# A change to a kernel

A Trainium2 kernel in raw Bass. Each change is traced through the code before it is run; then its result is given, and at the end why.

## The inputs

From the reference program:

~~~python
D_MODEL = 1024
BATCH = 1
SEQ = 1024
DEPTH = 1
DEC_BATCH = 1
DEC_SEQ = 64
PAST_LEN = 256
CHUNK = 64
Q_BLOCK = 128
N_FOX_HEADS = 16
FOX_HEAD_DIM = 64
FOX_WIDTH = N_FOX_HEADS * FOX_HEAD_DIM
N_RET_HEADS = 4
RET_KEY_DIM = 256
RET_VAL_DIM = 512
RET_QK_WIDTH = N_RET_HEADS * RET_KEY_DIM
RET_V_WIDTH = N_RET_HEADS * RET_VAL_DIM
MIX_WIDTH = FOX_WIDTH + RET_V_WIDTH
D_FF = 4 * D_MODEL
ROPE_BASE = 10000.0
EPS = 1e-6
B_FORGET_INIT = 3.0
IN_OFFSETS = (
    FOX_WIDTH,
    2 * FOX_WIDTH,
    3 * FOX_WIDTH,
    3 * FOX_WIDTH + N_FOX_HEADS,
    3 * FOX_WIDTH + N_FOX_HEADS + RET_QK_WIDTH,
    3 * FOX_WIDTH + N_FOX_HEADS + 2 * RET_QK_WIDTH,
    3 * FOX_WIDTH + N_FOX_HEADS + 2 * RET_QK_WIDTH + RET_V_WIDTH,
    3 * FOX_WIDTH + N_FOX_HEADS + 2 * RET_QK_WIDTH + 2 * RET_V_WIDTH,
    3 * FOX_WIDTH + N_FOX_HEADS + 2 * RET_QK_WIDTH + 2 * RET_V_WIDTH + D_MODEL,
)
kernel_name = "hybrid_fox_retention_stream_step"
_drawn_inputs = setup_inputs
def setup_inputs(seed: int = 0) -> dict:
    key = jax.random.key(seed)
    ks = jax.random.split(key, 20)
    nrm = jax.random.normal
    f32 = jnp.float32
    return {
        "x_prompt": nrm(ks[0], (BATCH, SEQ, D_MODEL), f32),
        "x_sample": nrm(ks[1], (DEC_BATCH, DEC_SEQ, D_MODEL), f32),
        "cache_fox_k": nrm(ks[2], (DEPTH, DEC_BATCH, PAST_LEN, N_FOX_HEADS, FOX_HEAD_DIM), f32),
        "cache_fox_v": nrm(ks[3], (DEPTH, DEC_BATCH, PAST_LEN, N_FOX_HEADS, FOX_HEAD_DIM), f32),
        "cache_fox_logf": jax.nn.log_sigmoid(B_FORGET_INIT + nrm(ks[4], (DEPTH, DEC_BATCH, PAST_LEN, N_FOX_HEADS), f32)),
        "state_ret": 0.25 * nrm(ks[5], (DEPTH, DEC_BATCH, N_RET_HEADS, RET_KEY_DIM, RET_VAL_DIM), f32),
        "g_attn": 1.0 + 0.01 * nrm(ks[6], (DEPTH, D_MODEL), f32),
        "w_in": nrm(ks[7], (DEPTH, D_MODEL, IN_WIDTH), f32) * (D_MODEL ** -0.5),
        "b_forget": B_FORGET_INIT + 0.1 * nrm(ks[8], (DEPTH, N_FOX_HEADS), f32),
        "g_ret_norm": 1.0 + 0.01 * nrm(ks[9], (DEPTH, RET_V_WIDTH), f32),
        "w_branch": jnp.concatenate([
            nrm(ks[10], (DEPTH, FOX_WIDTH, D_MODEL), f32) * (FOX_WIDTH ** -0.5),
            nrm(ks[11], (DEPTH, RET_V_WIDTH, D_MODEL), f32) * (RET_V_WIDTH ** -0.5)], axis=1),
        "w_out": nrm(ks[12], (DEPTH, D_MODEL, D_MODEL), f32) * (D_MODEL ** -0.5),
        "g_mlp": 1.0 + 0.01 * nrm(ks[13], (DEPTH, D_MODEL), f32),
        "w_up": nrm(ks[14], (DEPTH, D_MODEL, D_FF), f32) * (D_MODEL ** -0.5),
        "w_down": nrm(ks[15], (DEPTH, D_FF, D_MODEL), f32) * (D_FF ** -0.5),
        "g_final": 1.0 + 0.01 * nrm(ks[16], (D_MODEL,), f32),
    }
def setup_inputs(seed=0):
    import zlib
    import numpy as np
    out = dict(_drawn_inputs(seed))
    spreads = {}
    factors = {'cache_fox_logf': 39.176,
     'g_attn': 3.645,
     'g_ret_norm': 39.536,
     'g_mlp': 30.894,
     'g_final': 32.546,
     'cache_fox_k': 7.157,
     'cache_fox_v': 8.0}
    for name, (base, spread) in spreads.items():
        noise = np.random.default_rng([zlib.crc32(name.encode()), seed]).standard_normal(out[name].shape)
        drawn = base * np.exp(spread * noise) if base else spread * noise
        out[name] = __import__('jax').numpy.asarray(drawn.astype(out[name].dtype))
    for name, factor in factors.items():
        out[name] = (out[name] * factor).astype(out[name].dtype)
    return out
~~~

## The kernel

This version passes the check below. Parts that the changes do not touch are left out, as marked.

~~~python
from contextlib import ExitStack
import numpy as np
import concourse.bass as bass
from concourse import mybir
F32 = mybir.dt.float32
F32R = mybir.dt.float32r
ACT = mybir.ActivationFunctionType
ALU = mybir.AluOpType
AX = mybir.AxisListType.X
P = 128
D = 1024
DC = D // P
# ... lines 13 to 16 left out
TOKP = SEQ + P
TT = TOKP // P
# ... lines 19 to 21 left out
DF = 64
HR = 4
DK = 256
DV = 512
# ... lines 26 to 29 left out
KEYS = SEQ + PAST + P
S_KEY0 = SEQ
KT = KEYS // P
# ... lines 33 to 40 left out
    def sem(name):
        handles.append(nc.alloc_semaphore(name=f"{tag}_{name}"))
        return handles[-1]
# ... lines 44 to 57 left out
def rms_norm(nc, g, tag, x, load, gain, hi=None, lo=None, out=None):
    with ExitStack() as es:
        sb = lambda n, s, dt=F32: es.enter_context(nc.sbuf_tensor(f"{tag}_{n}", s, dt))
        sem = semaphores(nc, es, tag)
        gcol, sq, acc = sb("gcol", [P, DC]), sb("sq", [P, 2, TOK]), sb("acc", [P, TOK])
        rs, prod = sb("rs", [P, TOK]), sb("prod", [P, 2, TOK])
        loaded = [sem(f"loaded{c}") for c in range(DC)] if load is not None else None
        squared, summed = sem("squared"), sem("summed")
        total, logged, inverted = sem("total"), sem("logged"), sem("inverted")
        scaled, rounded, ready, stored = sem("scaled"), sem("rounded"), sem("gready"), [sem(f"stored{n}") for n in range(2)]
# ... lines 68 to 71 left out
        def _(sp):
# ... lines 73 to 76 left out
            if out is not None:
                for c in range(DC):
                    sp.wait_ge(scaled, c + 1)
# ... lines 80 to 83 left out
        def _(act):
# ... lines 85 to 95 left out
            nc.scalar.activation(rs[:], rs[:], ACT.Exp, scale=-0.5).then_inc(inverted, 1)
            if out is None:
                for c in range(DC):
                    act.wait_ge(scaled, c + 1)
                    nc.scalar.activation(hi[:, c, :], prod[:, c % 2, :], ACT.Copy).then_inc(rounded, 1)
        @block.gpsimd
        def _(pool):
            if out is None:
                for c in range(1, DC, 2):
                    pool.wait_ge(rounded, c + 1)
                    nc.gpsimd.tensor_tensor(lo[:, c, :], prod[:, c % 2, :], hi[:, c, :].bitcast(F32),
                                            ALU.subtract).then_inc(rest_odd, 1)
        @block.vector
        def _(dve):
# ... lines 110 to 116 left out
            dve.wait_ge(inverted, 1)
            dve.wait_ge(ready, 16)
            for c in range(DC):
# ... lines 120 to 125 left out
                nc.vector.scalar_tensor_tensor(prod[:, c % 2, :], x[:, c, :], gcol[:, c:c + 1], rs[:],
                                               ALU.mult, ALU.mult).then_inc(scaled, 1)
                if out is None and c % 2 == 0:
                    dve.wait_ge(rounded, c + 1)
                    nc.vector.tensor_tensor(lo[:, c, :], prod[:, c % 2, :], hi[:, c, :].bitcast(F32),
                                            ALU.subtract).then_inc(rest_even, 1)
# ... lines 132 to 138 left out
def values(nc, g, h_hi, h_lo):
    GROUP = 512
    with ExitStack() as es:
        sb = lambda n, s, dt=F32: es.enter_context(nc.sbuf_tensor(f"val_{n}", s, dt))
        sem = semaphores(nc, es, "val")
# ... lines 144 to 146 left out
        loaded, rounded, split = sem("loaded"), sem("rounded"), sem("split")
# ... lines 148 to 152 left out
        def _(sp):
            for n in range(2):
                sp.sem_inc(stored[n], 16)
            def load(i, j, splits):
                sp.wait_ge(split, splits)
# ... lines 158 to 178 left out
        def _(act):
            def round_group(i, j):
                act.wait_ge(loaded, 32 * i + 16 * (j + 1))
                nc.scalar.activation(w_hi[:, j], raw[:], ACT.Copy).then_inc(rounded, 1)
# ... lines 183 to 189 left out
        def _(dve):
            def take(i, j):
                dve.wait_ge(rounded, 2 * i + j + 1)
                nc.vector.tensor_tensor(w_lo[:, j], raw[:], w_hi[:, j].bitcast(F32),
                                        ALU.subtract).then_inc(split, 1)
# ... lines 195 to 211 left out
        def _(pe):
            with pe.Fori(0, 3) as i:
                for k in range(tiles):
                    j, t = k // TT, k % TT
                    if t == 0:
                        pe.wait_ge(split, 2 * i + j + 1)
# ... lines 218 to 228 left out
def features(nc, g, h_hi, h_lo, zf):
    with ExitStack() as es:
        sb = lambda n, s, dt=F32: es.enter_context(nc.sbuf_tensor(f"ft_{n}", s, dt))
        sem = semaphores(nc, es, "ft")
# ... lines 233 to 238 left out
        loaded, rounded, split = [sem(f"loaded{j}") for j in range(2)], sem("rounded"), sem("split")
# ... lines 240 to 252 left out
        def _(sp):
# ... lines 254 to 260 left out
            def next_load(t, j):
                sp.wait_ge(split, t - 1)
# ... lines 263 to 282 left out
        def _(pool):
            with pool.Fori(*rope) as i:
                for j in range(2):
                    pool.wait_ge(rope_products, 4 * i - 4 * rope[0] + 3 + j)
                    pool.wait_ge(stored[j], 16 * (i + 1))
                    nc.gpsimd.tensor_tensor(stage[:, j, :], prods[:, 2 * j, :], prods[:, 2 * j + 1, :],
                                            ALU.subtract if j == 0 else ALU.add).then_inc(rotated, 1)
        @block.scalar
        def _(act):
            def round_tile(t, j, nth):
                act.wait_ge(loaded[j], 16 * (nth + 1))
                nc.scalar.activation(w_hi[:, j], raw[:, j], ACT.Copy).then_inc(rounded, 1)
# ... lines 295 to 332 left out
        def _(dve):
            def rest(t, j):
                dve.wait_ge(rounded, t + 1)
                nc.vector.tensor_tensor(w_lo[:, j], raw[:, j], w_hi[:, j].bitcast(F32),
                                        ALU.subtract).then_inc(split, 1)
# ... lines 338 to 342 left out
            with dve.Fori(*rope) as i:
                rest(2 * i + 1, 1)
                for half, (table, n0, n1) in enumerate(((0, 0, 2), (1, 1, 3))):
# ... lines 346 to 348 left out
                    for dst, table in (((0, cos), (2, sin)) if half == 0 else ((1, sin), (3, cos))):
# ... lines 350 to 353 left out
                        nc.vector.tensor_tensor(pv[1][1], pv[1][0], tv[1][1], ALU.mult).then_inc(rope_products, 1)
            with dve.Fori(*silu) as i:
                for j in range(2):
# ... lines 357 to 363 left out
                    nc.vector.tensor_tensor(views[1][1], views[1][0], tv[1][1], ALU.mult).then_inc(silued, 1)
# ... lines 365 to 368 left out
        def _(pe):
            def tile(t, j):
                pe.wait_ge(split, t + 1)
# ... lines 372 to 388 left out
def decay(nc, g, zf):
    with ExitStack() as es:
        sb = lambda n, s, dt=F32: es.enter_context(nc.sbuf_tensor(f"dc_{n}", s, dt))
        sem = semaphores(nc, es, "dc")
# ... lines 393 to 411 left out
        def _(act):
            nc.scalar.activation(soft[:], zf[:], ACT.Abs).then_inc(step, 1)
            act.wait_ge(step, 1)
            nc.scalar.activation(neg_abs[:], soft[:], ACT.Exp, scale=-1.0).then_inc(step, 1)
# ... lines 416 to 418 left out
        def _(dve):
# ... lines 420 to 428 left out
            nc.vector.tensor_tensor(logf[:, 0:SEQ], low[:, 0:SEQ], soft[:, 0:SEQ],
                                    ALU.subtract).then_inc(logf_ready, 1)
            nc.vector.tensor_tensor(logf[:, S0:S0 + DEC], low[:, SEQ:TOK], soft[:, SEQ:TOK],
                                    ALU.subtract).then_inc(logf_ready, 1)
# ... lines 433 to 450 left out
def retention(nc, g):
# ... lines 452 to 460 left out
    VR = 3
    with ExitStack() as es:
        sb = lambda n, s, dt=F32: es.enter_context(nc.sbuf_tensor(f"rt_{n}", s, dt))
        sem = semaphores(nc, es, "rt")
        slots = lambda n, k: [sem(f"{n}{j}") for j in range(k)]
        q_raw, k_raw = sb("q_raw", [P, 2, TOKP]), sb("k_raw", [P, 2, TOKP])
        v_raw, s_raw = sb("v_raw", [P, VR, DV]), sb("s_raw", [P, 2, DV])
# ... lines 468 to 471 left out
        kt, kt_hi, kt_lo = sb("kt", [P, 2, 2, DK]), sb("kt_hi", [P, TT, DK], F32R), sb("kt_lo", [P, TT, DK], F32R)
# ... lines 473 to 488 left out
        scored, weighted, w_rounded, w_split = sem("scored"), sem("weighted"), sem("w_rounded"), sem("w_split")
        y_step, y_copied, squared, summed = sem("y_step"), sem("y_copied"), sem("squared"), sem("summed")
        state_tile, states_copied, states_summed = sem("state_tile"), sem("states_copied"), sem("states_summed")
        states_stored, total, logged, inverted = sem("states_stored"), sem("total"), sem("logged"), sem("inverted")
# ... lines 493 to 498 left out
        def _(sp):
# ... lines 500 to 505 left out
            def load_v(i, m):
# ... lines 507 to 509 left out
                sp.dma_start(v_raw[0:rows, m % VR, :], g.v_ret[i, row:row + rows, :]).then_inc(v_loaded[m % VR], 16)
# ... lines 511 to 576 left out
        def _(pool):
            def rest_k(i):
                pool.wait_ge(k_rounded, i + 1)
                nc.gpsimd.tensor_tensor(k_lo[:], k_raw[:], k_hi[:].bitcast(F32), ALU.subtract).then_inc(k_split, 1)
            def head(i, next_i):
                if next_i is not None:
                    rest_k(next_i)
                for c in range(NV):
                    pool.wait_ge(gate_loaded[c % 2], 32 * i + 16 * (c // 2 + 1))
                    if c == 0:
                        pool.wait_ge(inverted, i + 1)
# ... lines 588 to 594 left out
        def _(act):
            def round_k(i):
                act.wait_ge(k_loaded, 16 * (i + 1))
                nc.scalar.activation(k_hi[:], k_raw[:], ACT.Copy).then_inc(k_rounded, 1)
            def round_q(i):
                act.wait_ge(q_loaded, 16 * (i + 1))
                nc.scalar.activation(q_hi[:], q_raw[:], ACT.Copy).then_inc(q_rounded, 1)
            def round_v(i, m):
# ... lines 603 to 605 left out
                nc.scalar.activation(v_hi[0:rows, t, :], v_raw[0:rows, m % VR, :], ACT.Copy).then_inc(v_rounded, 1)
# ... lines 607 to 618 left out
            def head(i, next_i, first=False):
                for s, (b, j, n0, n) in enumerate(steps):
# ... lines 621 to 643 left out
                    if s == 11:
                        act.wait_ge(scored, NS * i + NS)
# ... lines 646 to 653 left out
                for m in range(TT):
# ... lines 655 to 657 left out
                    if m == 6:
# ... lines 659 to 663 left out
                        nc.scalar.activation(sums[:], sums[:], ACT.Exp, scale=-0.5).then_inc(inverted, 1)
# ... lines 665 to 677 left out
        def _(dve):
            nc.vector.memset(q_raw[:, :, TOK:TOKP], 0.0).then_inc(padded, 1)
            nc.vector.memset(k_raw[:, :, TOK:TOKP], 0.0).then_inc(padded, 1)
            nc.vector.memset(v_hi[DEC:P, TT - 1, :].bitcast(F32), 0.0).then_inc(padded, 1)
            nc.vector.memset(v_lo[DEC:P, TT - 1, :].bitcast(F32), 0.0).then_inc(padded, 1)
            def rest_q(i):
                dve.wait_ge(q_rounded, i + 1)
                nc.vector.tensor_tensor(q_lo[:], q_raw[:], q_hi[:].bitcast(F32), ALU.subtract).then_inc(q_split, 1)
            def rest_v(i, m):
# ... lines 687 to 689 left out
                nc.vector.tensor_tensor(v_lo[0:rows, t, :], v_raw[0:rows, m % VR, :],
                                        v_hi[0:rows, t, :].bitcast(F32), ALU.subtract).then_inc(v_split, 1)
# ... lines 692 to 702 left out
            def apply_gate(i, c):
                dve.wait_ge(gate_scaled, NV * i + c + 1)
                dve.wait_ge(o_stored[c % 2], 32 * i + 16 * (c // 2 + 1))
                nc.vector.scalar_tensor_tensor(out[:, c % 2, :], y[:, c, :], gain[:, c:c + 1], gate[:, c % 2, :],
                                               ALU.mult, ALU.mult).then_inc(gated, 1)
            def head(i, next_i, first=False):
                dve.wait_ge(table_loaded, 16 * (i + 1))
                dve.wait_ge(aux_loaded, 48 * (i + 1))
                for s, (b, j, n0, n) in enumerate(steps):
                    dve.wait_ge(scored, NS * i + s + 1)
# ... lines 713 to 715 left out
                    nc.vector.tensor_tensor(w[:, s % 2, 0:n], bank(4 + s % 2, n), table[:, off:off + n], ALU.mult)\
                        .then_inc(weighted, 1)
                    dve.wait_ge(w_rounded, NS * i + s + 1)
                    nc.vector.tensor_tensor(w_lo[:, s % 2, 0:n], w[:, s % 2, 0:n], w_hi[:, s % 2, 0:n].bitcast(F32),
                                            ALU.subtract).then_inc(w_split, 1)
                    if s % 2 == 1 and s // 2 < NPR:
# ... lines 722 to 725 left out
                        for m, t in enumerate(pairs[p]):
                            at = (6 + p % 2) * BANK + m * DK
                            nc.vector.tensor_scalar(kt[:, p % 2, m, :], psum[:, at:at + DK], cols[:, t:t + 1], None,
                                                    ALU.mult).then_inc(kt_decayed, 1)
# ... lines 730 to 733 left out
                    if s == 5:
                        for c in range(2):
                            last = nc.vector.tensor_tensor(qd[:, c, :], q_raw[:, c, SEQ:TOK], qdec[:], ALU.mult)
                        last.then_inc(q_decayed, 1)
                    if s == 7:
                        dve.wait_ge(s_rounded, i + 1)
                        nc.vector.tensor_tensor(s_lo[:], s_raw[:], s_hi[:].bitcast(F32), ALU.subtract)\
# ... lines 741 to 743 left out
                    if s == 9:
                        dve.wait_ge(qd_rounded, i + 1)
                        nc.vector.tensor_tensor(qd_lo[:], qd[:], qd_hi[:].bitcast(F32), ALU.subtract)\
# ... lines 747 to 750 left out
                nc.vector.scalar_tensor_tensor(new_state[:], s_raw[:].rearrange("p c n -> p (c n)"),
                                               cols[:, TT:TT + 1], psum[:, 4 * BANK:6 * BANK], ALU.mult, ALU.add)\
# ... lines 753 to 757 left out
                if next_i is not None:
                    rest_q(next_i)
                sum_squares(i, 2)
                if next_i is not None:
# ... lines 762 to 767 left out
            rest_q(0)
# ... lines 769 to 777 left out
        def _(pe):
            three = lambda a_hi, a_lo, b_hi, b_lo: ((a_hi, b_hi), (a_hi, b_lo), (a_lo, b_hi))
            def scores(i, s):
                b, j, n0, n = steps[s]
                for c in range(2):
                    for m, (k, q) in enumerate(three(k_hi, k_lo, q_hi, q_lo)):
                        last = nc.tensor.matmul(bank(4 + s % 2, n), k[:, c, j * P:(j + 1) * P], q[:, c, n0:n0 + n],
                                                start=(c == 0 and m == 0), stop=(c == 1 and m == 2))
                last.then_inc(scored, 1)
            def head(i, first=False):
# ... lines 788 to 793 left out
                for s, (b, j, n0, n) in enumerate(steps):
# ... lines 795 to 797 left out
                    if s % 2 == 1 and s // 2 < NPR:
# ... lines 799 to 801 left out
                        elif not first:
                            pe.wait_ge(states_copied, i)
                        for m, t in enumerate(pairs[p]):
                            for c in range(2):
                                at = (6 + p % 2) * BANK + m * DK + c * P
                                last = nc.tensor.transpose(psum[:, at:at + P], k_raw[:, c, t * P:(t + 1) * P], ident[:])
                        last.then_inc(transposed, 1)
                    pe.wait_ge(w_split, NS * i + s + 1)
                    pe.wait_ge(v_split, TT * i + v_order.index(j) + 1)
# ... lines 811 to 813 left out
                    elif new and b == 2:
                        pe.wait_ge(kt_decayed, TT * i + TT)
                    elif new and not first:
# ... lines 817 to 820 left out
                    for c in range(NV):
# ... lines 822 to 824 left out
                        if b == 2:
                            for kc in range(2):
                                for m, (st, q) in enumerate(three(s_hi, s_lo, qd_hi, qd_lo)):
                                    nc.tensor.matmul(dst, st[:, kc, vc], q[:, kc, :],
                                                     start=(kc == 0 and m == 0), stop=False)
                        for m, (v, x) in enumerate(three(v_hi, v_lo, w_hi, w_lo)):
# ... lines 831 to 834 left out
                for n, t in enumerate(v_order):
# ... lines 836 to 838 left out
                    for c in range(2):
                        for m, (k, v) in enumerate(three(kt_hi, kt_lo, v_hi, v_lo)):
# ... lines 841 to 844 left out
                    if n == 6:
                        pe.wait_ge(summed, 3 * i + 3)
                        for sl, (t0, width) in enumerate(SLABS):
# ... lines 848 to 854 left out
def fox(nc, g):
    UH = TT
    U = 2 * UH
    order = [4, 5, 6, 7, 3, 2, 8, 1, 0]
    units = [(j, u, (0 if u < UH - 1 else UH - 1), (u + 1 if u < UH - 1 else KT - UH + 1))
             for j in range(2) for u in order]
    groups = [(n, t0, min(4, kt - t0)) for n, (_, _, _, kt) in enumerate(units) for t0 in range(0, kt, 4)]
    NG = len(groups)
    last_group = [max(x for x, q in enumerate(groups) if q[0] == n) for n in range(U)]
    block_of = lambda u: (1 if u < 4 else 0) if u < UH - 1 else 2
# ... lines 865 to 867 left out
    before = (0, -1, 1)
    products = [(UH * j + n, j, x, a, b) for j in range(2)
                for n, x, a, b in ((4, 0, 0, 3), (5, 0, 3, 6), (6, 0, 6, 8), (9, 1, 0, 4), (9, 2, 0, 3))]
    takes = [(UH * j + n, j, x) for j in range(2) for n, x in ((7, 0), (10, 1), (10, 2))]
    with ExitStack() as es:
        sb = lambda n, s, dt=F32: es.enter_context(nc.sbuf_tensor(f"fx_{n}", s, dt))
        sem = semaphores(nc, es, "fx")
        two = lambda n: [sem(f"{n}{j}") for j in range(2)]
        k_raw, q_raw, v_raw = sb("k_raw", [P, 2, KEYS]), sb("q_raw", [P, 2, TOKP]), sb("v_raw", [P, 2, KT, DF])
        q_a, q_b = sb("q_a", [P, 2, TOKP], F32R), sb("q_b", [DF + 4, 2, TOKP], F32R)
        k_a, k_b = sb("k_a", [P, 2, KEYS], F32R), sb("k_b", [DF + 4, 2, KEYS], F32R)
        v_a = sb("v_a", [P, 2, KT, 2 * DF], F32R)
        e = sb("e", [P, 2, SEQ])
        pb = lambda part: (sb(f"{part}0", [P, 8, BANK], F32R), sb(f"{part}1", [P, 4, BANK], F32R),
                           sb(f"{part}2", [P, 3, P], F32R))
        p_hi, p_lo = pb("p_hi"), pb("p_lo")
        neg_max, rowsum, inv = sb("neg_max", [P, U]), sb("rowsum", [P, U]), sb("inv", [P, U])
        o_low, o_t = sb("o_low", [DF, 2, BANK]), sb("o_t", [DF, 2, TOK])
        ident, masks = sb("ident", [P, P]), sb("masks", [P, 2, P])
# ... lines 887 to 893 stand in the diff
        multiplied, o_lowered, o_added, o_stored = sem("multiplied"), sem("o_lowered"), sem("o_added"), two("o_stored")
        psum = g.psum
        block = es.enter_context(nc.Block())
        PAIRS = HF // 2
        def tiles_of(p, n, t0, nt):
            u = units[n][1]
            x = block_of(u)
            q = u * P - q0_of[x]
            return p[x][:, t0:t0 + nt, q:q + P]
        @block.sync
        def _(sp):
            def load_raw(i, j):
                rows = slice(j * DF, (j + 1) * DF)
                for half in (slice(0, DF), slice(DF, P)):
                    sp.dma_start(k_raw[half, j, 0:SEQ], g.qk_out[i + DC, rows, 0:SEQ]).then_inc(raw_loaded[j], 16)
                    sp.dma_start(k_raw[half, j, SEQ:SEQ + PAST], g.cache_kt[2 * i + j, :, :]).then_inc(raw_loaded[j], 16)
                    sp.dma_start(k_raw[half, j, SEQ + PAST:SEQ + PAST + DEC], g.qk_out[i + DC, rows, SEQ:TOK])\
                        .then_inc(raw_loaded[j], 16)
                    sp.dma_start(q_raw[half, j, 0:TOK], g.qk_out[i, rows, :]).then_inc(raw_loaded[j], 16)
                cols = bass.ds(i * P + j * DF, DF)
                sp.dma_start(v_raw[:, j, 0:8, :], g.v_out[0:SEQ, cols].rearrange("(t p) n -> p t n", p=P))\
                    .then_inc(raw_loaded[j], 16)
                sp.dma_start(v_raw[:, j, 8:10, :], g.cache_v[:, cols].rearrange("(t p) n -> p t n", p=P))\
                    .then_inc(raw_loaded[j], 16)
                sp.dma_start(v_raw[0:DEC, j, 10, :], g.v_out[SEQ:TOK, cols]).then_inc(raw_loaded[j], 16)
            def load_rows(i, j):
                sp.dma_start(q_b[DF:DF + 4, j, 0:TOK].bitcast(F32), g.q_rows[2 * i + j, :, :])\
                    .then_inc(rows_loaded[j], 16)
                sp.dma_start(k_b[DF:DF + 4, j, :].bitcast(F32), g.k_rows[2 * i + j, :, :]).then_inc(rows_loaded[j], 16)
            def store(i, j):
                sp.wait_ge(o_added, NB * (2 * i + j) + NB)
                sp.dma_start(g.o_fox[i, j * DF:(j + 1) * DF, :], o_t[:, j, :]).then_inc(o_stored[j], 16)
            def pair(i, next_i, first=False):
                if not first:
# ... lines 928 to 942 stand in the diff
            sp.wait_ge(padded, 4)
            load_raw(0, 0)
            load_rows(0, 0)
            load_raw(0, 1)
            for j in range(2):
                sp.sem_inc(o_stored[j], 16)
            pair(0, 1, first=True)
            with sp.Fori(1, PAIRS - 1) as i:
                pair(i, i + 1)
            pair(PAIRS - 1, None)
            store(PAIRS - 1, 1)
            for j in range(2):
# ... lines 955 to 965 stand in the diff
            nc.scalar.activation(ident_r[:], ident[:], ACT.Copy).then_inc(const_ready, 1)
            nc.scalar.activation(masks_r[:], masks[:], ACT.Copy).then_inc(const_ready, 1)
            act.wait_ge(padded, 4)
            def round_part(i, j, part):
                if part == 0:
                    act.wait_ge(raw_loaded[j], 11 * 16 * (i + 1))
                    nc.scalar.activation(k_a[:, j, :], k_raw[:, j, :], ACT.Copy).then_inc(rounded, 1)
                elif part == 1:
                    nc.scalar.activation(q_a[:, j, :], q_raw[:, j, :], ACT.Copy, scale=DF ** -0.5).then_inc(rounded, 1)
                elif part == 2:
                    nc.scalar.activation(q_b[0:DF, j, :], q_raw[0:DF, j, :], ACT.Copy,
                                         scale=DF ** -0.5).then_inc(rounded, 1)
                else:
                    nc.scalar.activation(v_a[:, j, :, 0:DF], v_raw[:, j, :, :], ACT.Copy).then_inc(rounded, 1)
            def exp(i, n, first):
                j, u, k0, kt = units[n]
                act.wait_ge(maxed, U * i + n + 1)
                if n >= 2:
                    act.wait_ge(transposed, NG * i + last_group[n - 2] + 1)
                elif not first:
                    act.wait_ge(transposed, NG * i - NG + last_group[n - 2 + U] + 1)
                s0 = (n % 2) * 2 * BANK
                nc.scalar.activation(e[:, n % 2, 0:kt * P], psum[:, s0:s0 + kt * P], ACT.Exp,
                                     bias=neg_max[:, n:n + 1], accum_out=rowsum[:, n:n + 1]).then_inc(exped, 1)
            def lower(i, j, x, first=False):
# ... lines 991 to 995 left out
                nc.scalar.activation(o_low[:, out_bank[x] % 2, 0:nq], psum[DF:P, at:at + nq],
                                     ACT.Copy).then_inc(o_lowered, 1)
            def pair(i, next_i, first=False):
                for n in range(U):
                    if n + 1 < U:
                        exp(i, n + 1, first)
                    elif next_i is not None:
                        exp(next_i, 0, False)
                    for step, j, x in takes:
                        if step == n:
                            lower(i, j, x, first)
                        elif step == n + U and not first:
                            lower(i - 1, j, x)
                    for x, (m, t0, nt) in enumerate(groups):
                        if m == n:
                            h3 = NB * (2 * i + n // UH)
                            act.wait_ge(transposed, NG * i + x + 1)
                            if n >= UH or not first:
                                act.wait_ge(multiplied, h3 - 2 if n % UH < 4 else h3)
# ... lines 1015 to 1022 left out
                    if UH + 1 <= n <= UH + 4 and next_i is not None:
                        if n == UH + 1:
                            act.wait_ge(multiplied, 2 * NB * i + NB)
                        round_part(next_i, 0, n - UH - 1)
            for part in range(4):
                round_part(0, 0, part)
            exp(0, 0, True)
            pair(0, 1, first=True)
            with act.Fori(1, PAIRS - 1) as i:
                pair(i, i + 1)
            pair(PAIRS - 1, None)
            for step, j, x in takes:
                if step >= U:
                    lower(PAIRS - 1, j, x)
        @block.vector
        def _(dve):
            nc.vector.memset(k_raw[:, :, SEQ + PAST + DEC:KEYS], 0.0).then_inc(padded, 1)
            nc.vector.memset(q_raw[:, :, TOK:TOKP], 0.0).then_inc(padded, 1)
# ... lines 1041 to 1069 stand in the diff
                if x == 0:
                    dve.wait_ge(o_stored[j], 16 * i + 16)
                nc.vector.tensor_tensor(o_t[:, j, q0:q0 + nq], psum[0:DF, at:at + nq],
                                        o_low[:, out_bank[x] % 2, 0:nq], ALU.add).then_inc(o_added, 1)
            def pair(i, next_i, first=False):
                for n in range(U):
                    if n + 2 < U:
                        row_max(i, n + 2)
# ... lines 1078 to 1086 stand in the diff
                        elif step == n + U and not first:
                            add(i - 1, j, x)
                    for x, (m, t0, nt) in enumerate(groups):
                        if m == n:
                            dve.wait_ge(p_rounded, NG * i + x + 1)
                            at = (4 + x % 2) * BANK
                            nc.vector.tensor_tensor(tiles_of(p_lo, n, t0, nt),
# ... lines 1094 to 1108 stand in the diff
            pair(PAIRS - 1, None)
            for step, j, x in takes:
                if step >= U:
                    add(PAIRS - 1, j, x)
        @block.tensor
        def _(pe):
            pe.wait_ge(const_ready, 2)
# ... lines 1116 to 1122 stand in the diff
                for t in range(0, kt, 4):
                    nt = min(4, kt - t)
                    out = psum[:, s0 + t * P:s0 + (t + nt) * P]
                    keys = slice((k0 + t) * P, (k0 + t + nt) * P)
                    masked = t + nt == kt
                    nc.tensor.matmul(out, q_a[:, j, q], k_a[:, j, keys], start=True, stop=False)
                    last = nc.tensor.matmul(out, q_b[:, j, q], k_b[:, j, keys], start=False, stop=not masked)
                    if masked:
                        last = nc.tensor.matmul(psum[:, s0 + (kt - 1) * P:s0 + kt * P], ident_r[:],
                                                masks_r[:, 0 if u < UH - 1 else 1, :], start=False, stop=True)
                last.then_inc(scored, 1)
            def transpose(i, n, first):
                pe.wait_ge(scaled, U * i + n + 1)
                for x, (m, t0, nt) in enumerate(groups):
                    if m == n:
                        if x >= 2 or not first:
                            pe.wait_ge(p_split, NG * i + x - 1)
                        for t in range(nt):
                            at = (4 + x % 2) * BANK + t * P
                            last = nc.tensor.transpose(psum[:, at:at + P], e[:, n % 2, (t0 + t) * P:(t0 + t + 1) * P],
                                                       ident[:])
                        last.then_inc(transposed, 1)
            def values(i, j, x, a, b, first=False):
                h3, at, nq = NB * (2 * i + j), out_bank[x] * BANK, nq_of[x]
                k0, end = (UH - 1, 3) if x == 2 else (0, 4 if x == 1 else 8)
# ... lines 1148 to 1153 stand in the diff
                    q = 0 if x == 2 else max(0, t * P - q0_of[x])
                    for m, p in enumerate((p_hi, p_lo)):
                        last = nc.tensor.matmul(psum[:, at + q:at + nq], v_a[:, j, k0 + t, :], p[x][:, t, q:nq],
                                                start=(t == 0 and m == 0), stop=(t == end - 1 and m == 1))
                if b == end:
                    last.then_inc(multiplied, 1)
            def pair(i, next_i, first=False):
                for n in range(U):
                    pe.wait_ge(exped, U * i + n + 1)
                    if n + 2 < U:
                        score(i, n + 2)
                    elif next_i is not None:
                        score(next_i, n + 2 - U)
                    transpose(i, n, first)
                    for step, j, x, a, b in products:
                        if step == n:
                            values(i, j, x, a, b, first)
                        elif step == n + U and not first:
# ... lines 1172 to 1178 left out
            for step, j, x, a, b in products:
                if step >= U:
                    values(PAIRS - 1, j, x, a, b)
def project(nc, g, tag, weights, tiles, source, resident, evict, extras=()):
    op, out, gate_src = evict["op"], evict["out"], evict.get("gate")
    with ExitStack() as es:
        sb = lambda n, s, dt=F32: es.enter_context(nc.sbuf_tensor(f"{tag}_{n}", s, dt))
        sem = semaphores(nc, es, tag)
# ... lines 1187 to 1190 left out
        gate = sb("gate", [P, 2, TOK]) if gate_src is not None else None
        loaded, x_loaded, gate_loaded = two("loaded"), two("x_loaded"), two("gate_loaded")
        rounded, split, x_rounded, x_split = sem("rounded"), sem("split"), sem("x_rounded"), sem("x_split")
# ... lines 1194 to 1199 left out
        def _(sp):
            def load(t):
                if t >= 2:
                    sp.wait_ge(split, t - 1)
                sp.dma_start(raw[:, t % 2].rearrange("p c n -> p (c n)"), weights(t)).then_inc(loaded[t % 2], 16)
            def load_gate(t):
                if gate is not None:
# ... lines 1207 to 1222 left out
        def _(act):
            def round_tile(t):
# ... lines 1225 to 1227 left out
                nc.scalar.activation(w_hi[:, t % 2], raw[:, t % 2], ACT.Copy).then_inc(rounded, 1)
# ... lines 1229 to 1236 left out
        def _(dve):
            done = [0]
            def rest(t):
                dve.wait_ge(rounded, t + 1)
                nc.vector.tensor_tensor(w_lo[:, t % 2], raw[:, t % 2], w_hi[:, t % 2].bitcast(F32),
                                        ALU.subtract).then_inc(split, 1)
            rest(0)
            for c in range(DC):
                dve.wait_ge(x_rounded, c + 1)
                nc.vector.tensor_tensor(x_lo[:, c, :], chunk(c), x_hi[:, c, :].bitcast(F32),
                                        ALU.subtract).then_inc(x_split, 1)
            for t in range(tiles):
# ... lines 1249 to 1251 left out
                if gate is not None:
                    dve.wait_ge(gate_loaded[t % 2], 16 * (t // 2 + 1))
                s = slab_views(psum, 3 * (t % 2), out[:, t, :])
                gv = slab_views(psum, 0, gate[:, t % 2, :]) if gate is not None else s
                for n in range(2):
# ... lines 1257 to 1259 left out
                    elif op in ("mul", "add"):
                        last = nc.vector.tensor_tensor(o, p, x, ALU.mult if op == "mul" else ALU.add)
                    else:
                        last = nc.vector.tensor_tensor(o, p, o, ALU.add)
                if op == "add_mul_add":
                    last.then_inc(step, 1)
                    dve.wait_ge(step, 2 * t + 1)
                    nc.vector.tensor_tensor(out[:, t, :], out[:, t, :], gate[:, t % 2, :], ALU.mult).then_inc(step, 1)
# ... lines 1268 to 1271 left out
        def _(pe):
            for t in range(tiles):
                pe.wait_ge(split, t + 1)
                if t >= 2:
                    pe.wait_ge(evicted, t - 1)
                for c in range(DC):
                    if t == 0:
                        pe.wait_ge(x_split, c + 1)
                    for n, (w, x) in enumerate(((w_hi, x_hi), (w_hi, x_lo), (w_lo, x_hi))):
                        for s, (t0, width) in enumerate(SLABS):
# ... lines 1282 to 1297 left out
def mlp(nc, g, x1, h_hi, h_lo):
    GROUPS = DFF // D
    NT = 2 * DC
    with ExitStack() as es:
        sb = lambda n, s, dt=F32: es.enter_context(nc.sbuf_tensor(f"ml_{n}", s, dt))
        sem = semaphores(nc, es, "ml")
# ... lines 1304 to 1306 left out
        loaded, rounded, split, multiplied = sem("loaded"), sem("rounded"), sem("split"), sem("multiplied")
# ... lines 1308 to 1312 left out
        def _(sp):
            with sp.Fori(0, GROUPS) as i:
                for k in range(NT):
                    src = g.w_up[DC * i + k, :, :] if k < DC else g.w_down[DC * i + k - DC, :, :]
                    sp.wait_ge(split, NT * i + k)
                    sp.dma_start(raw[:].rearrange("p c n -> p (c n)"), src).then_inc(loaded, 16)
        @block.scalar
        def _(act):
            def round_tile(i, k):
                act.wait_ge(loaded, 16 * (NT * i + k + 1))
                nc.scalar.activation(w_hi[:, k % 2], raw[:], ACT.Copy).then_inc(rounded, 1)
# ... lines 1324 to 1339 left out
        def _(dve):
            def rest(i, k):
                dve.wait_ge(rounded, NT * i + k + 1)
                nc.vector.tensor_tensor(w_lo[:, k % 2], raw[:], w_hi[:, k % 2].bitcast(F32), ALU.subtract)\
                    .then_inc(split, 1)
            def group(i, next_i):
                for k in range(NT):
# ... lines 1347 to 1351 left out
                    if k < DC:
# ... lines 1353 to 1356 left out
                        nc.vector.tensor_tensor(relu[:], relu[:], relu[:], ALU.mult).then_inc(squared, 1)
# ... lines 1358 to 1370 left out
        def _(pe):
            with pe.Fori(0, GROUPS) as i:
                for k in range(NT):
                    pe.wait_ge(split, NT * i + k + 1)
# ... lines 1375 to 1394 left out
def run(nc, a):
    with ExitStack() as es:
# ... lines 1397 to 1407 left out
        sb = lambda n, s, dt=F32: es.enter_context(nc.sbuf_tensor(n, s, dt))
# ... lines 1409 to 1451 left out
def _tables():
    f = np.float32
    inv = (f(10000.0) ** (-np.arange(0, DK, 2, dtype=f) / f(DK))).astype(f)
# ... lines 1455 to 1515 left out
~~~

## The check

Each version is built for the chip and then run in the instruction-level simulator with its race detector on. The run must end, and the outputs must be finite and agree with the reference within bounds. A version can fail by a data race, a semaphore race, a deadlock, NaN or inf, wrong values, a read of memory that it has not written, or a refusal by the build. The simulator fills memory that was never written with NaN and refuses most reads of bytes that still belong to an earlier tile.

## Change 1, to the kernel above

~~~diff
--- before.py
+++ after.py
@@ -887,7 +887,7 @@
         ident_r, masks_r = sb("ident_r", [P, P], F32R), sb("masks_r", [P, 2, P], F32R)
         raw_loaded, rows_loaded = two("raw_loaded"), two("rows_loaded")
         const_loaded, const_ready, padded = sem("const_loaded"), sem("const_ready"), sem("padded")
-        rounded, split = sem("rounded"), sem("split")
+        rounded, split_q, split_kv = sem("rounded"), sem("split_q"), sem("split_kv")
         scored, maxed, exped, inverted, scaled = (sem("scored"), sem("maxed"), sem("exped"), sem("inverted"),
                                                   sem("scaled"))
         transposed, p_rounded, p_split = sem("transposed"), sem("p_rounded"), sem("p_split")
@@ -928,15 +928,16 @@
                     sp.wait_ge(scored, U * i)
                 load_rows(i, 1)
                 if next_i is not None:
-                    sp.wait_ge(split, 6 * i + 3)
+                    sp.wait_ge(split_q, 2 * i + 1)
+                    sp.wait_ge(split_kv, 4 * i + 2)
                     load_raw(next_i, 0)
                 if not first:
                     store(i - 1, 1)
                 if next_i is not None:
-                    sp.wait_ge(split, 6 * i + 6)
+                    sp.wait_ge(scored, U * i + UH + 1)
+                    load_rows(next_i, 0)
+                    sp.wait_ge(split_kv, 4 * i + 4)
                     load_raw(next_i, 1)
-                    sp.wait_ge(scored, U * i + UH)
-                    load_rows(next_i, 0)
                 store(i, 0)
             sp.dma_start(ident[:], g.ident_t).then_inc(const_loaded, 16)
             sp.dma_start(masks[:], g.masks).then_inc(const_loaded, 16)
@@ -955,11 +956,17 @@
                 sp.wait_ge(o_stored[j], 16 * PAIRS + 16)
         @block.gpsimd
         def _(pool):
+            def split_head(i, j):
+                n = 8 * i + 4 * j
+                pool.wait_ge(rounded, n + 1)
+                nc.gpsimd.tensor_tensor(k_b[0:DF, j, :], k_raw[0:DF, j, :], k_a[0:DF, j, :].bitcast(F32),
+                                        ALU.subtract).then_inc(split_kv, 1)
+                pool.wait_ge(rounded, n + 4)
+                nc.gpsimd.tensor_tensor(v_a[:, j, :, DF:P], v_raw[:, j, :, :], v_a[:, j, :, 0:DF].bitcast(F32),
+                                        ALU.subtract).then_inc(split_kv, 1)
             with pool.Fori(0, PAIRS) as i:
-                for n, (j, u, k0, kt) in enumerate(units):
-                    pool.wait_ge(inverted, U * i + n + 1)
-                    nc.gpsimd.tensor_scalar(e[:, n % 2, 0:kt * P], e[:, n % 2, 0:kt * P], inv[:, n:n + 1], None,
-                                            ALU.mult).then_inc(scaled, 1)
+                for j in range(2):
+                    split_head(i, j)
         @block.scalar
         def _(act):
             act.wait_ge(const_loaded, 32)
@@ -1041,29 +1048,23 @@
             nc.vector.memset(v_raw[DEC:P, :, 10, :], 0.0).then_inc(padded, 1)
             nc.vector.memset(q_b[DF:DF + 4, :, TOK:TOKP].bitcast(F32), 0.0).then_inc(padded, 1)
             dve.wait_ge(padded, 4)
-            def split_part(i, j, part):
-                n = 8 * i + 4 * j
-                if part == 0:
-                    dve.wait_ge(rounded, n + 1)
-                    nc.vector.tensor_tensor(k_b[0:DF, j, :], k_raw[0:DF, j, :], k_a[0:DF, j, :].bitcast(F32),
-                                            ALU.subtract).then_inc(split, 1)
-                elif part == 1:
-                    dve.wait_ge(rounded, n + 2)
-                    nc.vector.scalar_tensor_tensor(q_a[DF:P, j, :], q_raw[DF:P, j, :], DF ** -0.5,
-                                                   q_a[DF:P, j, :].bitcast(F32), ALU.mult,
-                                                   ALU.subtract).then_inc(split, 1)
-                else:
-                    dve.wait_ge(rounded, n + 4)
-                    nc.vector.tensor_tensor(v_a[:, j, :, DF:P], v_raw[:, j, :, :], v_a[:, j, :, 0:DF].bitcast(F32),
-                                            ALU.subtract).then_inc(split, 1)
+            def rest_q(i, j):
+                dve.wait_ge(rounded, 8 * i + 4 * j + 2)
+                nc.vector.scalar_tensor_tensor(q_a[DF:P, j, :], q_raw[DF:P, j, :], DF ** -0.5,
+                                               q_a[DF:P, j, :].bitcast(F32), ALU.mult,
+                                               ALU.subtract).then_inc(split_q, 1)
             def row_max(i, n):
                 j, u, k0, kt = units[n]
                 dve.wait_ge(scored, U * i + n + 1)
                 s0 = (n % 2) * 2 * BANK
                 nc.vector.reduce_max(neg_max[:, n:n + 1], psum[:, s0:s0 + kt * P], AX, negate=True).then_inc(maxed, 1)
-            def invert(i, n):
+            def scale(i, n):
+                kt = units[n][3]
                 dve.wait_ge(exped, U * i + n + 1)
                 nc.vector.reciprocal(inv[:, n:n + 1], rowsum[:, n:n + 1]).then_inc(inverted, 1)
+                dve.wait_ge(inverted, U * i + n + 1)
+                nc.vector.tensor_scalar(e[:, n % 2, 0:kt * P], e[:, n % 2, 0:kt * P], inv[:, n:n + 1], None,
+                                        ALU.mult).then_inc(scaled, 1)
             def add(i, j, x):
                 q0, nq, at = q0_of[x], nq_of[x], out_bank[x] * BANK
                 dve.wait_ge(o_lowered, NB * (2 * i + j) + x + 1)
@@ -1078,9 +1079,9 @@
                     elif next_i is not None:
                         row_max(next_i, n + 2 - U)
                     if n + 1 < U:
-                        invert(i, n + 1)
+                        scale(i, n + 1)
                     elif next_i is not None:
-                        invert(next_i, 0)
+                        scale(next_i, 0)
                     for step, j, x in takes:
                         if step == n:
                             add(i, j, x)
@@ -1094,15 +1095,14 @@
                                                     psum[:, at:at + nt * P].rearrange("p (t n) -> p t n", n=P),
                                                     tiles_of(p_hi, n, t0, nt).bitcast(F32),
                                                     ALU.subtract).then_inc(p_split, 1)
-                    if n in (2, 3, 5):
-                        split_part(i, 1, (2, 3, 5).index(n))
-                    if n - UH in (2, 3, 5) and next_i is not None:
-                        split_part(next_i, 0, (2, 3, 5).index(n - UH))
-            for part in range(3):
-                split_part(0, 0, part)
+                    if n == 3:
+                        rest_q(i, 1)
+                    if n == UH + 3 and next_i is not None:
+                        rest_q(next_i, 0)
+            rest_q(0, 0)
             row_max(0, 0)
             row_max(0, 1)
-            invert(0, 0)
+            scale(0, 0)
             pair(0, 1, first=True)
             with dve.Fori(1, PAIRS - 1) as i:
                 pair(i, i + 1)
@@ -1116,7 +1116,8 @@
             def score(i, n):
                 j, u, k0, kt = units[n]
                 if n % UH == 0:
-                    pe.wait_ge(split, 6 * i + 3 * j + 3)
+                    pe.wait_ge(split_q, 2 * i + j + 1)
+                    pe.wait_ge(split_kv, 4 * i + 2 * j + 1)
                     pe.wait_ge(rows_loaded[j], 32 * i + 32)
                 q = slice(u * P, (u + 1) * P)
                 s0 = (n % 2) * 2 * BANK
@@ -1148,6 +1149,7 @@
                 if a == 0:
                     last_unit = UH * j + (3 if x == 0 else UH - 1)
                     pe.wait_ge(p_split, NG * i + last_group[last_unit] + 1)
+                    pe.wait_ge(split_kv, 4 * i + 2 * j + 2)
                     if not (first and j == 0 and x < 2):
                         pe.wait_ge(o_added, h3 + before[x])
                 for t in range(a, b):
~~~

### Trace

1. Hunks in order.
 - Semaphores: `split` becomes `split_q` and `split_kv`.
 - Sync `pair`: waits before `load_raw` are rewritten; `load_rows(next_i, 0)` moves ahead of `load_raw(next_i, 1)`, behind `scored >= U*i+UH+1`.
 - GpSimd: scaling of `e` goes; `split_head` writes `k_b[0:DF, j]` and `v_a[.., DF:P]`, two `split_kv` per head.
 - Vector: `split_part` shrinks to `rest_q` (one `split_q`); `invert` becomes `scale`, which also multiplies `e` by `inv` and increments `scaled`.
 - Vector `pair` and prologue: calls renamed, `rest_q` at n = 3 and n = 12.
 - Tensor `score`: waits `split_q >= 2i+j+1` and `split_kv >= 4i+2j+1`.
 - Tensor `values`: new wait `split_kv >= 4i+2j+2`.

2. Counts. UH = 9, U = 18. `rounded` gets 4 per head: k_a at 8i+4j+1, q_a at +2, q_b[0:DF] at +3, v_a hi at +4. `split_kv` after head (0,0) is 2, after (0,1) 4, after (i,1) 4i+4. `split_q` is 1, 2, and 2i+2. These agree with the thresholds.

3. Legality of the GpSimd work. Both `tensor_tensor` instructions use SBUF only, so the rule that GpSimd cannot touch PSUM is kept. The operands start at partition 0, and an F32R output from a GpSimd subtract is already printed in `rms_norm`. The Vector `tensor_scalar` on `e` is SBUF with a [P,1] scalar. Legal.

4. Does `load_raw(i+1, 0)` overwrite raw data still read? Readers are the four rounds, `rest_q` and both GpSimd subtracts. `split_kv >= 4i+2` follows `rounded >= 8i+4`, which covers every round of head 0; `split_q >= 2i+1` covers `rest_q`. Closed.

5. Does `load_raw(i+1, 1)` miss `rest_q(i, 1)`? No `split_q` wait stands beside it. But `scored >= 18i+10` means unit 9 is scored, and `score(i, 9)` waited `split_q >= 2i+2`. The order follows through the tensor queue. `split_kv >= 4i+4` covers the rounds and the GpSimd reads.

6. `load_rows(i+1, 0)` writes rows 64 to 67 of q_b and k_b for head 0. Their readers are units 0 to 8; `scored >= 18i+10` covers all of them. `score(i, 9)` needs `rows_loaded[1]`, issued at the head of the same sync `pair`, so no cycle appears.

7. GpSimd runs freely ahead: may it overwrite `k_b[0:DF, 0]` while head 0 is scored? For pair i+1 it waits `rounded >= 8(i+1)+1`, incremented by `round_part(next_i, 0, 0)` at scalar step n = 10. Before that, `exp(i, 11)` waited `maxed`, which follows `scored` of unit 11, past all of head 0. The v_a low half follows `rounded` of part 3, after `multiplied >= 2*NB*i+NB`, so head 0's values are finished. The scalar rounds of head 1 stand in left-out lines; they write k_a and v_a with the same readers, but their waits are not visible.

8. `scale`. The reciprocal writes `inv`, then `dve.wait_ge(inverted, U*i+n+1)` precedes the read. The Trainium skill's vector page says the drain does not make a same-engine read-after-write safe; this wait does. `e[:, n%2]` is complete after `exped`, and is read by `transpose` after `scaled >= U*i+n+1`. The next `exp` on that slot waits for the transposes of unit n-2. Ordered.

9. Deadlock around `scale`? At step n the vector engine does row_max(n+2), scale(n+1), then group subtracts of n. `exped` for n+1 needs the transposes of n-1, whose `p_split` needs at most groups of n-1, done in the previous step. Middle trip n = 8: exp(9) needs transposes of 7, ready. At n = 17, `scale(next_i, 0)` needs transposes of 16, also ready. No cycle.

10. `values` new wait. First trip: step n = 4, head 0, `split_kv >= 2`. Head 1: n = 13, `>= 4`. Carried-over products for i-1, j = 1 ask `>= 4i`. Chunks with a > 0 follow on the same queue. The v_a low half has its wait.

11. Removed wait in `score`. The old line `pe.wait_ge(split, 6*i + 3*j + 3)` counted the third part, which had waited `rounded >= n+4`. That carried k_a, q_a, q_b and v_a. The new pair carries: `split_q` after `rounded >= n+2`, hence q_a and k_a; `split_kv >= 4i+2j+1` after `rounded >= n+1`, hence k_a and k_b. Who carries q_b[0:DF], written by round part 2 with `rounded` n+3? `score` executes `nc.tensor.matmul(out, q_b[:, j, q], k_b[:, j, keys], ...)`, reading partitions 0 to 67 of q_b. `rows_loaded[j]` orders only rows 64 to 67.

12. Is another edge present in steady state? `score(i+1, 0)` runs at tensor step n = 16 after `exped` of unit 16, which the scalar queue issues at its step 15, after the next head's rounds at steps 10 to 13. That covers later pairs. For head 1, `score(i, 9)` is at step 7 after `exped` of unit 7; the scalar rounds for it are left out, though the old vector code took its parts at steps 2, 3 and 5, which suggests cover.

13. First trip, pair 0, head 0. The scalar queue issues `round_part(0, 0, 0..3)`, then `exp(0, 0, True)`. The tensor engine must score unit 0 before any `exped` exists, since `exp` waits `maxed`, which waits `scored`. So its waits are const_ready >= 2, split_q >= 1, split_kv >= 1, rows_loaded[0] >= 32. `const_ready` is incremented before part 0. The GpSimd increment of 1 needs only `rounded >= 1`, the vector one only `rounded >= 2`. Nothing waits for `rounded >= 3`. The scalar write of `q_b[0:DF, 0, :]` and the matmul read of columns 512 to 639 are unordered. The prologue call itself is left out, but the printed `score` holds the waits.

14. What would timing show? The GpSimd subtract over 1408 columns at about 2.6 cycles per element takes about 3 µs after part 0; parts 1 and 2 take about 1.15 µs each. The data has probably landed by then, so values may be right and NaN is unlikely to be read. The missing edge remains for the race detector.

15. Weighing. The moved loads, the new GpSimd role and `scale` all hold on printed lines. The one fault is q_b[0:DF] for the first scores of pair 0, unordered on every schedule. Forecast: a data race between the scalar write and the tensor read of q_b; never-written memory is a less likely first symptom, given the durations.

Verdict before the run: it fails with a data race (chance of passing: 8 in 100).

### Result

The version failed with a data race.

~~~text
RaceCondition: Single-core race (core 0)
READ(fx_q_b) without proper synchronization with prior op WRITE(fx_q_b) which is Activation instruction #360, but this READ is only synchronized with Activation instructions through #359.
Prior Instruction I-4971 : ACT Activation out=[dt.float32r@fx_q_b_set:[[2304, 64], [1, 1152]]] in=[dt.float32@fx_q_raw_set:[[2304, 64], [1, 1152]], 0, 0.125, 0] func=ActivationFunctionType.Copy  update:S[fx_rounded]++1
Current Instruction I-6283 :  PE Matmult out=[dt.float32@psum_set:[[4096, 128], [1, 512]]] in=[dt.float32r@fx_k_b_set:[[2816, 68], [1, 512]], dt.float32r@fx_q_b_set+512:[[2304, 68], [1, 128]]] start_tensor_calc=False stop_tensor_calc=True tile_size=(128, 128) tile_position=(0, 0) 
~~~

## Trying a fix

Steps 11 and 13 found it: #360 is round part 2 writing `q_b[0:DF, 0, :]`, #359 the `q_a` round; the read at `fx_q_b+512` is unit 4's. `score` must wait for `rounded` 8i+4j+3, no more than the removed wait implied, sparing `rest_q` a later wait.

~~~diff
--- before.py
+++ after.py
@@ -1118,4 +1118,5 @@
                 if n % UH == 0:
                     pe.wait_ge(split_q, 2 * i + j + 1)
+                    pe.wait_ge(rounded, 8 * i + 4 * j + 3)
                     pe.wait_ge(split_kv, 4 * i + 2 * j + 1)
                     pe.wait_ge(rows_loaded[j], 32 * i + 32)
~~~

The third `rounded` increment of each head comes from the `q_b` activation, so the tensor queue now follows that write for both heads and every pair. Activation increments stay in queue order, so uncounted ones are safe. The old `score` wait implied `rounded` 8i+4j+4, so this weaker wait should close no new cycle. What remains is a second fault hidden behind the first, most likely around head 1's left-out rounds or the moved loads. Chance of passing: 88 in 100.

The patched version passed the check.

The run confirms that ordering `score` after `q_b[0:DF]` removes the race, and no second fault showed; the patched version was not run on a chip. The patch cures the fault. For head 0 it gives up only the overlap of the first scores with that round; step 12 shows the scores of later pairs already ordered. A later `rounded` threshold in `rest_q` would be another place. That head 1 rounds in the same order rests on left-out lines. The "unit 4" named with the patch is the entry of `units` whose `u` is 4; it stands first in the list, and the trace counts it as unit 0.

## Why change 1 failed

The deciding rule is in the Trainium skill's architecture overview: engines run in parallel and synchronize only through semaphores. Before the change, `pe.wait_ge(split, 6 * i + 3 * j + 3)` reached `q_b` through the vector queue, whose third part had waited for `rounded` at `n + 4`. A chip is exposed too: the matmul could take stale `q_b`. How often the timing would hide this is not run.

The trace in hindsight. The forecast before the run was right. Step 11 decided it, by listing what the removed `split` wait carried, and step 13 placed the race at the first score, as the run does. The patched version keeps the moved loads, the GpSimd subtracts and `scale`, so those passed the check together. Steps 7 and 12 rested partly on left-out lines for the head 1 rounds, and step 13 on the left-out prologue call. Step 15 therefore claims too much where it says that the moved loads, the GpSimd role and `scale` "all hold on printed lines". Step 14's guess that the data has landed in time stays not run.

To carry over. When one counted semaphore is split by producer, list every write and every read that the old threshold implied, including those by a third engine whose increment it passed on, and find an ordering, by a new wait or by one already there, for each write that the consumer reads or overwrites and for each read whose bytes it overwrites.
